# A change to a kernel

A Trainium2 kernel in raw Bass. Each change is traced through the code before it is run; then its result is given, and at the end why.

## The inputs

From the reference program:

~~~python
D_MODEL = 1024
BATCH = 1
SEQ = 512
DEPTH = 1
DEC_BATCH = 8
DEC_SEQ = 8
PAST_LEN = 4096
PAGE_SIZE = 128
N_META = 16
D_LRU = 1024
LRU_BLOCKS = 16
LRU_BW = D_LRU // LRU_BLOCKS
LRU_CONV = 4
LRU_C = 8.0
ML_HEADS = 4
D_ML = 1024
ML_DH = D_ML // ML_HEADS
MLSTM_CHUNK = 64
D_FF = 2816
FFN_CONV = 3
N_IN = D_LRU + 4 * D_ML + 2 * ML_HEADS + 2 * D_MODEL
EPS = 1e-6
kernel_name = "hawk_mlstm_parallel_gated_convffn_step"
~~~

The reference program's inputs, by name, type and shape:

~~~text
x_prompt: float32 [1, 512, 1024]
x_sample: float32 [8, 8, 1024]
state_lru_conv: float32 [1, 8, 3, 1024]
state_lru_h: float32 [1, 8, 1024]
state_mlstm_C: float32 [1, 8, 4, 256, 256]
state_mlstm_n: float32 [1, 8, 4, 256]
state_mlstm_m: float32 [1, 8, 4]
state_ffn_conv: float32 [1, 8, 2, 5632]
meta_tokens: float32 [16, 1024]
norm1_g: float32 [1, 1024]
w_in: float32 [1, 1024, 7176]
b_in: float32 [1, 7176]
lru_conv_w: float32 [1, 4, 1024]
lru_conv_b: float32 [1, 1024]
lru_w_r: float32 [1, 16, 64, 64]
lru_b_r: float32 [1, 1024]
lru_w_i: float32 [1, 16, 64, 64]
lru_b_i: float32 [1, 1024]
lru_lambda: float32 [1, 1024]
mlstm_head_g: float32 [1, 1024]
w_branch_a: float32 [1, 1024, 1024]
w_branch_b: float32 [1, 1024, 1024]
w_out: float32 [1, 1024, 1024]
norm2_g: float32 [1, 1024]
w_up: float32 [1, 1024, 5632]
ffn_conv_w: float32 [1, 3, 5632]
ffn_conv_b: float32 [1, 5632]
w_down: float32 [1, 2816, 1024]
final_g: float32 [1024]
~~~

## The kernel

This version passes the check below. Parts that the changes do not touch are left out, as marked.

~~~python
import numpy as np
import concourse.bass as bass
from concourse import mybir
from contextlib import ExitStack
F32 = mybir.dt.float32
F32R = mybir.dt.float32r
ALU = mybir.AluOpType
ACT = mybir.ActivationFunctionType
AX = mybir.AxisListType
ds = bass.ds
D = 1024
P = 128
KT = D // P
SEQ, META = 512, 16
TP = SEQ + META
NB, LS = 8, 8
# ... lines 17 to 21 left out
TD = T - META
# ... lines 23 to 25 left out
NS = NB + 1
HEADS, DH = 4, 256
LW, FW = 4, 3
FF = 2816
UPT = 2 * FF // P
# ... lines 31 to 46 left out
C_LC = (640, 768)
C_FC = 896
NROW = 15
COL_GROUPS = ((0, 8), (8, NROW))
ROWS = [128, 80, 116, 88, 44, 96, 96] + [88] * 8
# ... lines 52 to 55 left out
B_OUT = B_WB + 8
# ... lines 57 to 72 left out
for h_ in range(-1, HEADS):
# ... lines 74 to 90 left out
UH = UN // 2
# ... lines 92 to 97 left out
TW = TT * P
# ... lines 99 to 116 left out
T_WB = T_NEXT
T_OUT = T_WB + 8
# ... lines 119 to 124 left out
LINE = 256
SHIFT = 192
UP0 = FW - 1
US0 = UP0 + SEQ
UG = FW - 1 + LS
UW_F = US0 + UG * NS
CV_N = SEQ + UG * NB
NPAIR = UPT // 2
QK = KT // 2
QN = QK * P
QT = (TD + 2) // 2 + 1
QS = T - QT - M0
UH_F = SEQ + UP0 - QS
GROUP, LAG, GROUPS = 4, 5, 6
RING = 7
def group_size(g):
    return min(GROUP, NPAIR - GROUP * g)
def down_at(i):
    g, step = divmod(i - LAG, GROUP)
    return (g, 2 * step) if 0 <= g < GROUPS - 2 and i < NPAIR else None
def weight_order():
# ... lines 146 to 167 stand in the diff
        yield "D", g1, m
    for m in range(3, 8):
        yield "D", g0, m
        yield "D", g1, m
PIECES = tuple(weight_order())
UNIT = {key: n for n, key in enumerate(PIECES)}
DOWN = tuple(key for key in PIECES if key[0] == "D")
DOWN_AT = {key: n for n, key in enumerate(DOWN)}
QUARTER = {"B11": 0, "B21": 1, "T1": 2, "B22": 3, "T3": 4, "T2": 0, "T4": 1}
SUM_AT = {"T3": 1, "T1": 2, "T2": 3, "T4": 4}
X_FIRST = {"B11": 1, "T3": 2}
X_LATER = {"B21": 1, "T1": 2, "T2": 3, "T4": 4, "B22": 5}
def x_count(op, k):
    return 2 * k + X_FIRST[op] if op in X_FIRST else 2 * QK + 5 * k + X_LATER[op]
FINAL = 8 * (GROUPS - 2)
PE_ONCE = {name: n + 1 for n, name in enumerate(("rms_turned", "gate_psum", "gate_summed", "lc_done", "gt_done", "n_turned", "ssum_done", "fc_done"))}
ACT_ONCE = {name: n + 1 for n, name in enumerate(("rms_copied", "lam_exp", "gate_copied", "gate_evicted", "gate_exp", "lc_ready", "guard_ready", "n_ready", "frms", "fc_evicted"))}
def pair_in(i):
    return 32 * (i // 2 + 1)
def rounded(*key):
    return UNIT[key] + 1
def split_done(*key):
    return UNIT[key] + 1
def unit_done(*key):
    return T_FFN + UNIT[key] + 1
def down_out_count(n):
# ... lines 194 to 199 stand in the diff
    def __call__(self, ins):
        ins.then_inc(self.sem, 1)
        self.n += 1
        return ins
    def wait(self):
        self.eng.wait_ge(self.sem, self.base + self.n)
    def link(self, ins):
        self(ins)
        self.wait()
    def loop(self, first, last, per, body):
        start = self.n
        with self.eng.Fori(first, last) as i:
# ... lines 212 to 216 left out
def grouped(ap, g):
    return ap.rearrange("p (b l) -> p b l", l=g)
# ... lines 219 to 225 left out
def hybrid_layer(nc, a, o):
    w_in, b_in = a["w_in"][0], a["b_in"][0]
    ctx = ExitStack()
    with ctx:
        base = 16512
        def sb(name, shape, off, dt=F32):
            return nc.alloc_sbuf_tensor_at(name, shape, dt, offset=base + off)
        def sem(name):
            return ctx.enter_context(nc.semaphore(name))
# ... lines 235 to 259 left out
        SB = SB_HEAD
# ... lines 261 to 331 left out
        xdiff = sb("x_diff", [P, QT], o_h + 20 * QN + TB + 4 * QK * QT)
        rrow = sb("rms_row", [P, T], o_h + 81632)
        flast = sb("f_last", [P, UPT, 18], o_h + 81632)
        xfour = sb("x_four", [P, QT], o_h + 81632 + TB)
        rbc = sb("rstd", [P, T - M0], o_p + 512 * NROW + 1024 + 1024 + 8 * TW + 1312 - 1024)
        fout = sb("f_out", [18 * FC_SET, FC, P], o_c + 3 * TB)
        gh = [sb(f"gh{s}", [P, GROUP, TD], o_h + SB + LINE - 96 + 8 * GROUP * TD * s, F32R) for s in range(2)]
        gl = [sb(f"gl{s}", [P, GROUP, TD], o_h + SB + LINE - 96 + 8 * GROUP * TD * s + 4 * GROUP * TD, F32R) for s in range(2)]
        f_ring = 8 * QK * WS
        ring_at = [o_h + 63200 + f_ring * s if s < 4 else f_ring * (s - 4) for s in range(RING)]
        fhi = [sb(f"f_hi{s}", [P, QK * WS], ring_at[s], F32R) for s in range(RING)]
# ... lines 343 to 355 stand in the diff
        x_at = [r + 4 * QK * QT * n for n in range(12)] + [o_h + 40 * QN, o_p + 512 * NROW + 1024]
        assert x_at[11] + 4 * QK * QT <= o_b
        fxh = {op: sb(f"fx_{op}", [P, QK, QT], x_at[2 * n], F32R) for n, op in enumerate(x_ops)}
        fxl = {op: sb(f"fx_{op}_lo", [P, QK, QT], x_at[2 * n + 1], F32R) for n, op in enumerate(x_ops)}
# ... lines 360 to 387 left out
        cols = sb("cols", [P, NROW * P], o_p)
# ... lines 389 to 421 left out
        ring = ctx.enter_context(nc.psum_tensor("ring", [P, 2, 2, 512], F32))
        bank = ctx.enter_context(nc.psum_tensor("bank", [P, 4, 512], F32))
        wide = [ring[:, s].rearrange("p h t -> p (h t)") for s in range(2)]
# ... lines 425 to 432 left out
        def bank2(s):
            return bank[:, 2 * s:2 * s + 2].rearrange("p h t -> p (h t)")
# ... lines 435 to 440 left out
        def ring_bank(n):
            return ring[:, n % 4 // 2, n % 2]
        def turned(n):
            if n < 8:
                return ring_bank(n // 2)[:, SPLIT * (n % 2):SPLIT * (n % 2) + SPLIT]
            return ring_bank(n)[:, 0:T - SPLIT]
        def first_z(g):
# ... lines 448 to 460 stand in the diff
        fsum = late_ring[0][:, 0:2], late_ring[0][:, 512:512 + TT - 2]
        CUT = META + 2 * P
        w_loaded = [sem("w_loaded0"), sem("w_loaded1")]
        pair_loaded = [sem("pair_loaded0"), sem("pair_loaded1")]
        w_hi, w_lo, piece_rounded, piece_split = sem("w_hi"), sem("w_lo"), sem("piece_rounded"), sem("piece_split")
        tile_done, tile_evicted = sem("tile_done"), sem("tile_evicted")
# ... lines 467 to 499 left out
        hb_hi, hb_lo, m_done, m_hi, m_lo = (
            sem("hb_hi"), sem("hb_lo"), sem("m_done"), sem("m_hi"), sem("m_lo"))
# ... lines 502 to 509 stand in the diff
        fin_sq, fin_acc, fin_gain, fin_first, fin_last, fin_sum, fin_root, fin_rms, fin_turned = (
            sem("fin_sq"), sem("fin_acc"), sem("fin_gain"), sem("fin_first"), sem("fin_last"), sem("fin_sum"),
# ... lines 512 to 518 left out
        pe_once, act_once = sem("pe_once"), sem("act_once")
# ... lines 520 to 523 left out
        block = ctx.enter_context(nc.Block())
        @block.sync
        def _(sp):
# ... lines 527 to 541 left out
            def load_tile(dst, sems, i):
# ... lines 543 to 547 left out
                else:
                    sp.dma_start(dst[0:TAIL, i], xp[SEQ - TAIL:SEQ]).then_inc(sems[i], 16)
# ... lines 550 to 592 left out
            sp.wait_ge(act_once, ACT_ONCE["rms_copied"])
# ... lines 594 to 687 left out
            sp.wait_ge(tile_done, T_WA + 8)
# ... lines 689 to 708 left out
            def load_heads(h):
# ... lines 710 to 712 left out
                for j in range(2):
                    sp.dma_start(grouped(hb[:, 2 * h + j, N0:T], PAIR), late_pairs(rows_[:, j, N0:TW])).then_inc(ht_in, 16)
# ... lines 715 to 774 left out
            sp.wait_ge(act_once, ACT_ONCE["n_ready"])
            sp.dma_start(o["p_mlstm_n"].rearrange("l b h (i p) -> (l b h i) p", p=P), n_rows[0:8, :]).then_inc(n_out, 16)
            sp.dma_start(o["s_mlstm_n"].rearrange("l b h (i p) -> (l b h i) p", p=P), n_rows[8:72, :]).then_inc(n_out, 16)
# ... lines 778 to 784 stand in the diff
            def load_down(g, m):
                n = DOWN_AT["D", g, m]
                if n >= 2:
                    sp.wait_ge(piece_split, split_done(*DOWN[n - 2]))
# ... lines 789 to 799 left out
            sp.wait_ge(x2_lo, x_count("B22", QK - 1))
# ... lines 801 to 829 left out
            sp.wait_ge(act_once, ACT_ONCE["fc_evicted"])
# ... lines 831 to 836 left out
            sp.dma_start(y[0:TD - SEQ, TT - 1, 0:6 * P], ydram[SEQ:TD, 0:6 * P]).then_inc(y_in, 16)
# ... lines 838 to 840 left out
            for i in range(TT):
# ... lines 842 to 845 left out
                else:
                    sp.dma_start(ys, y[0:TD - SEQ, i]).then_inc(y_out, 16)
# ... lines 848 to 851 left out
        def _(pool):
# ... lines 853 to 855 left out
            st.wait()
# ... lines 857 to 863 left out
            st.wait()
# ... lines 865 to 868 left out
            st.wait()
# ... lines 870 to 876 left out
            st.wait()
            for j in range(1, 4):
                st(pool.memset(mask[2 * PAIR * j:2 * PAIR * j + PAIR, 1, :], NEG))
            st.wait()
            def lo(b, slot, n):
                pool.wait_ge(w_hi, b)
                pool.tensor_tensor(spaced(wlo[:, slot]), packed(stage[:, slot, 0:n]), spaced(whi[:, slot]).bitcast(F32),
                                   ALU.subtract).then_inc(w_lo, 1)
# ... lines 885 to 922 left out
        def _(act):
# ... lines 924 to 976 left out
            def columns(t, m0, m1):
                act.wait_ge(tile_done, t + 1)
                for m in range(m0, m1):
                    c0 = 0 if m else C_N2
                    ins = act.activation(cols[:, P * m + c0:P * m + ROWS[m]],
# ... lines 982 to 1177 left out
            def query_hi(h, c):
                act.wait_ge(qe_done, 6 * h + 2)
                act.activation(qh[c % 2][:, :, :], qe[:, :, P * c:P * c + P], ACT.Copy).then_inc(head_hi, 1)
            def state_hi(h, c):
                act.wait_ge(z_evicted, NZ * h + c + 1)
                act.activation(ch[:, :, :], cp[h % 2][:, :, :], ACT.Copy).then_inc(head_hi, 1)
# ... lines 1184 to 1207 left out
            act.wait_ge(tile_done, T_WB)
# ... lines 1209 to 1212 left out
            def wb_pair(i):
                for j in range(2):
# ... lines 1215 to 1219 left out
                    act.activation(flat(mh[:, ds(f, 1), M0:]), flat(merged[:, ds(f, 1), M0:]), ACT.Copy).then_inc(m_hi, 1)
            wb_pair(0)
            act.wait_ge(pe_once, PE_ONCE["n_turned"])
            act.activation(n_rows[:, :], by[0:72, 0:P], ACT.Copy).then_inc(act_once, 1)
# ... lines 1224 to 1226 left out
            def piece_hi(n):
# ... lines 1228 to 1236 left out
                if n >= RING:
                    act.wait_ge(tile_done, unit_done(*PIECES[n - RING]))
                act.activation(in_blocks(fhi[n % RING], key), packed(piece(key)), ACT.Copy).then_inc(piece_rounded, 1)
            def ahead(*key):
                if UNIT[key] + RING < len(PIECES):
                    piece_hi(UNIT[key] + RING)
            def gain(f):
                return cols[:, C_N2 + f:C_N2 + f + 1]
            def x_high(op, k, in_, f=None):
                act.activation(fxh[op][:, k], in_, ACT.Copy, scale=1.0 if f is None else gain(f)).then_inc(x2_hi, 1)
            act.wait_ge(m_lo, 8)
            for f in range(8):
                b, t, k_ = B_OUT + f, T_OUT + f, f % QK
# ... lines 1250 to 1274 left out
                elif f == 6:
                    piece_hi(2)
                    piece_hi(3)
            act.wait_ge(tile_done, T_OUT + 8)
            act.wait_ge(w_lo, B_FFN)
            for n in range(4, RING):
                if n == 5:
# ... lines 1282 to 1345 stand in the diff
                    act.wait_ge(fin_acc, m - 2)
                act.activation((facc if m == 0 else fsq[1 + m % 2])[:, META:T], resid[:, m, META:], ACT.Square
                               ).then_inc(fin_sq, 1)
                act.wait_ge(fin_sq, m + 1)
# ... lines 1350 to 1363 stand in the diff
            ahead("D", g1, 1)
            square(0)
            ahead("D", g1, 2)
            square(1)
            ahead("D", g0, 3)
            square(2)
            ahead("D", g1, 3)
            ahead("D", g0, 4)
            square(3)
            full = UPT // FC_SET
            rest = 18 * (UPT - FC_SET * full)
            act.wait_ge(pe_once, PE_ONCE["fc_done"])
            st(act.activation(flat(fout[:, 0:full]), bank2(0)[0:18 * FC_SET, 0:P * full], ACT.Copy))
            st.wait()
            act.activation(fout[0:rest, full], bank2(0)[0:rest, P * full:P * full + P], ACT.Copy
                           ).then_inc(act_once, 1)
# ... lines 1380 to 1391 left out
            for i in range(TT):
# ... lines 1393 to 1397 left out
                act.activation(y[0:n, i, 6 * P:D], final(i)[0:n], ACT.Copy, scale=rmsf[0:n, i:i + 1]).then_inc(y_act, 1)
        @block.vector
        def _(dve):
            st = Chain(dve, dve_step)
            stt, ts, tt, cpy = dve.scalar_tensor_tensor, dve.tensor_scalar, dve.tensor_tensor, dve.tensor_copy
            def mul_add(out, in0, scalar, in1, op0=ALU.mult, op1=ALU.add):
                return stt(out=out, in0=in0, scalar=scalar, in1=in1, op0=op0, op1=op1)
# ... lines 1405 to 1422 left out
            def xn_low(n):
                f, t0, t1 = job(n)
                dve.wait_ge(xn_hi, n + 1 if n >= 8 else n // 2 * 2 + 2)
                mul_add(xl[:, f, t0:t1], turned(n), cols[:, C_N1 + f:C_N1 + f + 1], xh[:, f, t0:t1].bitcast(F32),
                        ALU.mult, ALU.subtract).then_inc(xn_lo, 1)
# ... lines 1428 to 1431 left out
            def x_copy(n):
                f, t0, t1 = job(n)
                dve.wait_ge(tile_evicted, T_XN + n)
                cpy(x_raw[:, f, t0:t1], turned(n)).then_inc(tile_evicted, 1)
# ... lines 1436 to 1474 left out
            for g in range(2):
                hist = cols[:, C_LC[g]:C_LC[g] + 96].rearrange("p (b l f) -> p f b l", l=LW - 1, f=8)
# ... lines 1477 to 1491 left out
            def conv(f):
# ... lines 1493 to 1503 left out
            def first(ap):
                return ap[:, sam].rearrange("p (b l) -> p b l", l=LS)[:, :, 0]
            def before(ap):
# ... lines 1507 to 1673 left out
            for h in range(HEADS):
# ... lines 1675 to 1710 left out
                for c in range(TT):
# ... lines 1712 to 1822 left out
                    for j in range(2):
# ... lines 1824 to 1829 left out
                        mul_add(grouped(hb[:, f, N0:T], PAIR), late_pairs(bank2(j)[:, N0:TW]), gcol,
                                grouped(so[s][:, j, N0:T], PAIR), ALU.mult, ALU.mult).then_inc(head_done, 1)
# ... lines 1832 to 1836 left out
            tt(spaced(wlo[:, b % 2]), packed(stage[:, b % 2, 0:D]), spaced(whi[:, b % 2]).bitcast(F32), ALU.subtract).then_inc(w_lo, 1)
            def wb_pair(i):
                for j in range(2):
                    f, t = 2 * i + j, T_WB + 2 * i + j
                    g_, m_ = gbs[:, ds(f, 1), M0:], merged[:, ds(f, 1), M0:]
                    dve.wait_ge(tile_done, t + 1)
                    dve.wait_ge(tile_evicted, t)
                    tt(flat(g_), of(wide[(T_WB + j) % 2], M0), flat(g_), ALU.mult).then_inc(tile_evicted, 1)
                    dve.wait_ge(tile_evicted, t + 1)
                    tt(flat(m_), flat(m_), flat(g_), ALU.add).then_inc(m_done, 1)
# ... lines 1847 to 1863 left out
            dve.wait_ge(tile_evicted, T_OUT)
            def weight_sums(i):
                dve.wait_ge(pair_loaded[i % 2], pair_in(i))
                w = fst[i % 2]
                tt(w[:, 4], w[:, 3], w[:, 2], ALU.subtract).then_inc(t_done, 1)
                tt(w[:, 2], w[:, 2], w[:, 0], ALU.subtract).then_inc(t_done, 1)
            def weight_sum_two(i):
                w = fst[i % 2]
                dve.wait_ge(t_done, 4 * i + 2)
                dve.wait_ge(piece_split, split_done("B11", i))
                tt(w[:, 0], w[:, 2], w[:, 3], ALU.subtract).then_inc(t_done, 1)
            def weight_sum_four(i):
                w = fst[i % 2]
                dve.wait_ge(t_done, 4 * i + 3)
                dve.wait_ge(piece_split, split_done("B21", i))
                tt(w[:, 1], w[:, 1], w[:, 0], ALU.add).then_inc(t_done, 1)
# ... lines 1880 to 1883 left out
            def x_low(op, k, in_, f=None):
                dve.wait_ge(x2_hi, x_count(op, k))
                if f is None:
                    tt(fxl[op][:, k], in_, fxh[op][:, k].bitcast(F32), ALU.subtract).then_inc(x2_lo, 1)
                else:
                    mul_add(fxl[op][:, k], in_, gain(f), fxh[op][:, k].bitcast(F32), ALU.mult, ALU.subtract).then_inc(x2_lo, 1)
            st(dve.memset(rbc[:, :], 0.0))
            for f in range(8):
                t, k_ = T_OUT + f, f % QK
                one, two = halves_of(f)
                dve.wait_ge(x_rescaled, f + 1)
                dve.wait_ge(tile_done, t + 1)
                tt(resid[:, f, M0:], of(wide[t % 2], M0), resid[:, f, M0:], ALU.add).then_inc(tile_evicted, 1)
                dve.wait_ge(tile_evicted, t + 1)
                if f < QK:
                    tt(xdiff[:, :], one, two, ALU.subtract).then_inc(x2_sum, 1)
                    x_low("B11", k_, one, f)
                    x_low("T3", k_, xdiff[:, :], f)
                else:
                    n = QK + 3 * k_
                    dve.wait_ge(x2_hi, x_count("T3", k_))
                    mul_add(xsum[:, k_], two, gain(f), xsum[:, k_]).then_inc(x2_sum, 1)
                    dve.wait_ge(x2_sum, n + 1)
                    mul_add(xdiff[:, :], halves_of(k_)[0], gain(k_), xsum[:, k_], ALU.mult, ALU.subtract).then_inc(x2_sum, 1)
                    dve.wait_ge(x2_sum, n + 2)
                    mul_add(xfour[:, :], one, gain(f), xdiff[:, :]).then_inc(x2_sum, 1)
# ... lines 1910 to 1918 left out
                else:
                    st.wait()
                tt(rbc[:, :], rbc[:, :], xsq[:, :], ALU.add).then_inc(sq_added, 1)
# ... lines 1922 to 1925 left out
                elif f == 6:
                    weight_sum_two(0)
                    weight_sum_four(0)
            dve.wait_ge(sq_added, 8)
            dve.wait_ge(act_once, ACT_ONCE["frms"])
            st(dve.reciprocal(rbc[:, :], rbc[:, :]))
            def accumulate(m):
                dve.wait_ge(fin_sq, m + 1)
# ... lines 1934 to 2045 stand in the diff
                down_evict(GROUPS - 1, m)
                if m == 0:
# ... lines 2048 to 2050 left out
                    st.wait()
# ... lines 2052 to 2060 left out
            dve.wait_ge(tile_done, unit_done("D", GROUPS - 1, 7))
            for t0, t1 in ((META, CUT), (CUT, T)):
                tt(resid[:, 7, t0:t1], of_down(z, t0, t1), resid[:, 7, t0:t1], ALU.add).then_inc(fin_first, 1)
            for n, (t0, t1) in enumerate(((META, CUT), (CUT, T))):
                dve.wait_ge(fin_first, n + 1)
                ts(f7[:, t0:t1], resid[:, 7, t0:t1], cols[:, C_FG + 7:C_FG + 8], None, ALU.mult).then_inc(fin_last, 1)
            dve.wait_ge(fin_sq, 9)
            dve.wait_ge(fin_acc, 6)
            tt(facc[:, CUT:T], facc[:, CUT:T], fsq[2][:, CUT:T], ALU.add).then_inc(fin_acc, 1)
# ... lines 2070 to 2082 left out
        def _(pe):
# ... lines 2084 to 2097 left out
            def gemm(b, t, bslot, tslot, kn, xh_, xl_, wait_k=None, m0=M0):
                pe.wait_ge(w_lo, b + 1)
                begin(t)
                split_product(wide[tslot], bslot, kn, xh_, xl_, wait_k, m0=m0).then_inc(tile_done, 1)
            pe.wait_ge(const_done, 2)
            pe.wait_ge(n1_in, 16)
            pe.transpose(ring_bank(3)[:, 0:8], rows[0:8, 0, :], ident[0:8, 0:8]).then_inc(tile_done, 1)
# ... lines 2105 to 2108 left out
            def row_transposes(t, m0, m1):
# ... lines 2110 to 2112 left out
                last.then_inc(tile_done, 1)
# ... lines 2114 to 2140 left out
            def gate_sums():
                pe.wait_ge(gate_sel_ready, 1)
                pe.wait_ge(act_once, ACT_ONCE["gate_copied"])
# ... lines 2144 to 2204 left out
            def lru_gates(p):
# ... lines 2206 to 2221 left out
                for hf in range(2):
                    c_ = slice(UH * hf, UH * hf + UH)
# ... lines 2224 to 2272 left out
            for h in range(HEADS):
# ... lines 2274 to 2288 left out
                def values(c):
# ... lines 2290 to 2317 left out
                    def outer():
# ... lines 2319 to 2324 left out
                        if c < 4:
                            pe.wait_ge(head_lo, lows(h, "keys", c))
                            for ii in range(2):
                                c_ = slice(P * ii, P * ii + P)
# ... lines 2329 to 2410 left out
            for f in range(2, 8):
                t = T_WB + f
                gemm(B_WB + f, t, (B_WB + f) % 2, t % 2, KT, xh, xl)
                if f == 4:
                    pe.wait_ge(act_once, ACT_ONCE["n_ready"])
# ... lines 2416 to 2423 stand in the diff
                    if i == 0:
                        pe.wait_ge(x2_lo, x_count(op, kk))
                    for m, (w_, x_) in enumerate(((w, fxh[op]), (w, fxl[op]), (l, fxh[op]))):
                        last = pe.matmul(z[:, 0:QT], w_[:, kk * WS:kk * WS + P], x_[:, kk], start=first and kk == 0 and m == 0,
                                         stop=kk == QK - 1 and m == 2, skip_group_check=True)
                last.then_inc(tile_done, 1)
            def down_product(g, m):
                n, z, kn = UNIT["D", g, m], down_out(g, m), group_size(g)
                w, l = fhi[n % RING], flo[n % RING]
                pe.wait_ge(piece_split, split_done("D", g, m))
                first, last_ = g < GROUPS - 1, g != GROUPS - 2
                for kk in range(kn):
                    pe.wait_ge(g_lo, GROUP * g + kk + 1)
                    for o_, (w_, x_) in enumerate(((w, gh[g % 2]), (w, gl[g % 2]), (l, gh[g % 2]))):
                        for t0, t1 in ((META, HALF_D), (HALF_D, T)):
                            last = pe.matmul(of_down(z, t0, t1), w_[:, kk * WS:kk * WS + P], x_[:, kk, t0 - META:t1 - META],
                                             start=first and kk == 0 and o_ == 0, stop=last_ and kk == kn - 1 and o_ == 2,
                                             skip_group_check=True)
                last.then_inc(tile_done, 1)
# ... lines 2443 to 2508 stand in the diff
                                            flast[:, ft:ft + w_ // 18].rearrange("p f r -> p (f r)"), ident[:, :])
                    last.then_inc(pe_once, 1)
# ... lines 2511 to 2516 left out
            def turn_out(i, f):
                n = P if i < TT - 1 else TD - SEQ
# ... lines 2519 to 2522 left out
            pe.wait_ge(tile_evicted, down_out_count(FINAL + 7))
            sums(facc, range(2), stop=False)
            pe.wait_ge(fin_gain, 7)
            pe.wait_ge(act_once, ACT_ONCE["fc_evicted"])
# ... lines 2527 to 2564 left out
~~~

## The check

Each version is built for the chip and then run in the instruction-level simulator with its race detector on. The run must end, and the outputs must be finite and agree with the reference within bounds. A version can fail by a data race, a semaphore race, a deadlock, NaN or inf, wrong values, a read of memory that it has not written, or a refusal by the build. The simulator fills memory that was never written with NaN and refuses most reads of bytes that still belong to an earlier tile.

## Change 1, to the kernel above

~~~diff
--- before.py
+++ after.py
@@ -146,22 +146,20 @@
     for i in range(NPAIR):
         d = down_at(i)
         yield "B11", i
-        yield "B21", i
+        yield "T1", i
+        if d:
+            yield "D", *d
         if i:
             yield "T4", i - 1
-        if d:
-            yield "D", *d
         yield "T2", i
-        if i:
-            yield "B22", i - 1
-        yield "T1", i
+        yield "B21", i
+        yield "B22", i
         if d:
             yield "D", d[0], d[1] + 1
         yield "T3", i
     g0, g1 = GROUPS - 2, GROUPS - 1
     yield "D", g0, 0
     yield "T4", NPAIR - 1
-    yield "B22", NPAIR - 1
     yield "D", g0, 1
     yield "D", g0, 2
     for m in range(3):
@@ -194,6 +192,10 @@
     return T_FFN + n
 def parts(i, n):
     return 3 * i + n
+def added(i, block):
+    return 3 * i + {"C11": 1, "C12": 2, "C22": 3}[block]
+def scaled(i, block):
+    return 4 * i + {"C11": 1, "C12": 2, "C22": 3, "C21": 4}[block]
 class Chain:
     def __init__(self, eng, sem):
         self.eng, self.sem, self.base, self.n = eng, sem, 0, 0
@@ -343,13 +345,11 @@
         flo = [sb(f"f_lo{s}", [P, QK * WS], ring_at[s] + 4 * QK * WS, F32R) for s in range(RING)]
         r = f_ring * (RING - 4)
         up = sb("up", [P, 2, UW_F], r)
-        cv = sb("conv", [P, 2, CV_N + 4], r + 8 * UW_F)
-        r += 8 * UW_F + 8 * (CV_N + 4)
-        pr = sb("product", [P, TD], r)
-        r += 4 * TD
-        s_one, s_three = sb("sum_one", [P, QT], r), sb("sum_three", [P, QT], r + 1184)
-        s_two = [sb(f"sum_two{s}", [P, QT], r + 2 * 1184 + 1184 * s) for s in range(2)]
-        r += 4 * 1184
+        r += 8 * UW_F
+        s_one, s_two, s_five = sb("sum_one", [P, QT], r), sb("sum_two", [P, QT], r + 1184), sb("part_five", [P, QT], r + 2 * 1184)
+        r += 3 * 1184
+        gated = sb("gated", [P, CV_N], r)
+        r += 4 * CV_N + 5888
         dst = [sb(f"d_stage{s}", [P, QN], r + 4 * QN * s) for s in range(2)]
         r += 8 * QN
         x_ops = ("B11", "T3", "B21", "T1", "T2", "T4", "B22")
@@ -448,13 +448,18 @@
             return bank2(g)[:, SPLIT - BEGIN:] if g < RAW else wide[(T_U + g) % 2]
         def halves(m0):
             return (m0, HALF), (HALF, T)
-        acc_banks = ((bank[:, 0], bank[:, 1], bank[:, 2]), (bank[:, 3], ring[:, 0, 0], ring[:, 0, 1]))
-        def acc(i, c):
-            return acc_banks[i % 2][c]
+        pool_ = bank[:, :, :].rearrange("p h t -> p (h t)")
+        cv = (pool_[:, 0:CV_N], pool_[:, 2048 - CV_N:])
+        sample_product = pool_[:, CV_N:CV_N + TD - SEQ]
+        acc_a = (pool_[:, 1024 - QT:1024], pool_[:, 1024:1024 + QT])
+        acc_b, acc_c = ring[:, 0, 0, 0:QT], ring[:, 0, 1, 0:QT]
+        middle = pool_[:, 512:1536]
+        def acc(i, op):
+            return {"B21": acc_b, "T1": acc_c, "B22": acc_c}[op] if op in ("B21", "T1", "B22") else acc_a[i % 2]
         def down_out(g, m):
             if g < GROUPS - 2:
                 return wide[1]
-            return (wide[1], bank2(0), wide[0], bank2(1))[m % 4 if m < 7 else 0]
+            return (wide[1], wide[0], middle, wide[1], wide[0], bank2(1), wide[0], wide[1])[m]
         late_ring = wide
         def final(i):
             return bank[:, i, 0:2 * P] if i < 4 else late_ring[1][:, 0:2 * P]
@@ -502,8 +507,7 @@
         xsq_done, sq_added, x2_hi, x2_lo, x2_sum = (
             sem("xsq_done"), sem("sq_added"), sem("x2_hi"), sem("x2_lo"), sem("x2_sum"))
         d_loaded, t_done, part_copied = [sem("d_loaded0"), sem("d_loaded1")], sem("t_done"), sem("part_copied")
-        c11_added, c11_scaled, c12_added, c21_scaled, c22_added = (
-            sem("c11_added"), sem("c11_scaled"), sem("c12_added"), sem("c21_scaled"), sem("c22_added"))
+        sum_added, sum_scaled, val_conv, hist_done = sem("sum_added"), sem("sum_scaled"), sem("val_conv"), sem("hist_done")
         up_ready, tap_done = sem("up_ready"), sem("tap_done")
         gate_conv, gelu_done, prod_done, g_hi, g_lo = (
             sem("gate_conv"), sem("gelu_done"), sem("prod_done"), sem("g_hi"), sem("g_lo"))
@@ -778,7 +782,7 @@
             w_up, w_down = a["w_up"][0], a["w_down"][0]
             def load_pair(i):
                 if i >= 2:
-                    sp.wait_ge(piece_split, split_done("B22", i - 2))
+                    sp.wait_ge(piece_split, split_done("T4", i - 2))
                 for q0, c0 in ((0, P * i), (2, FF + P * i)):
                     sp.dma_start(fst[i % 2][:, q0:q0 + 2].rearrange("p q (k m) -> p (q k) m", m=P),
                                  w_up.rearrange("(k p) m -> p k m", p=P)[:, :, c0:c0 + P]).then_inc(pair_loaded[i % 2], 16)
@@ -1282,64 +1286,76 @@
                     act.wait_ge(pe_once, PE_ONCE["ssum_done"])
                     act.activation(rbc[:, :], of(wide[1], M0), ACT.Sqrt, scale=1.0 / D, bias=eps).then_inc(act_once, 1)
                 piece_hi(n)
-            def first_part(i):
+            hist = cols[:, C_FC:C_FC + P * NB].rearrange("p (b c) -> p b c", c=P)
+            def history(i, j):
+                ft = i + UPT // 2 * j
+                if i:
+                    act.wait_ge(gate_conv if j else val_conv, i)
+                act.activation(grouped(up[:, j, US0:UW_F - UG], UG)[:, :, 0:FW - 1], hist[:, :, ft:ft + UPT + 1:UPT], ACT.Copy
+                               ).then_inc(hist_done, 1)
+            def part_one(i):
                 act.wait_ge(tile_done, unit_done("B11", i))
                 if i:
-                    act.wait_ge(c11_scaled, i)
-                act.activation(s_one[:, 0:QS], acc(i, 0)[:, 0:QS], ACT.Copy).then_inc(part_copied, 1)
-            def second_part(i):
+                    act.wait_ge(sum_added, added(i - 1, "C11"))
+                act.activation(s_one[:, 0:QS], acc(i, "B11")[:, 0:QS], ACT.Copy).then_inc(part_copied, 1)
+            def part_five(i):
+                act.wait_ge(tile_done, unit_done("T1", i))
+                if i:
+                    act.wait_ge(sum_added, added(i - 1, "C22"))
+                act.activation(s_five[:, :], acc(i, "T1"), ACT.Copy).then_inc(part_copied, 1)
+            def part_two(i):
                 act.wait_ge(tile_done, unit_done("T2", i))
-                if i >= 2:
-                    act.wait_ge(up_ready, 2 * (i - 2) + 2)
-                act.activation(s_two[i % 2][:, 0:QS], acc(i, 0)[:, 0:QS], ACT.Copy).then_inc(part_copied, 1)
-            def third_part(i):
-                act.wait_ge(tile_done, unit_done("T3", i))
                 if i:
-                    act.wait_ge(up_ready, 2 * (i - 1) + 2)
-                act.activation(s_three[:, :], acc(i, 0)[:, 0:QT], ACT.Copy).then_inc(part_copied, 1)
+                    act.wait_ge(sum_added, added(i - 1, "C12"))
+                act.activation(s_two[:, 0:QS], acc(i, "T2")[:, 0:QS], ACT.Copy).then_inc(part_copied, 1)
             def first_tap(i, j):
                 ft = i + UPT // 2 * j
-                act.wait_ge(up_ready, 2 * i + j + 1)
+                act.wait_ge(up_ready, 2 * i + (1 if j else 2))
+                act.wait_ge(hist_done, 2 * i + 2)
                 if i:
-                    act.wait_ge(prod_done, i)
-                act.activation(cv[:, j, 0:CV_N], up[:, j, 0:CV_N], ACT.Identity,
+                    act.wait_ge(prod_done if j else g_lo, i)
+                act.activation(cv[j], up[:, j, 0:CV_N], ACT.Identity,
                                scale=cols[:, C_FCW[0] + ft:C_FCW[0] + ft + 1], bias=cols[:, C_FCB + ft:C_FCB + ft + 1]
                                ).then_inc(tap_done, 1)
             def gelu(i):
                 act.wait_ge(gate_conv, i + 1)
-                act.activation(cv[:, 1, 0:CV_N], cv[:, 1, 0:CV_N], ACT.Gelu_apprx_tanh).then_inc(gelu_done, 1)
+                act.activation(gated[:, 0:CV_N], cv[1], ACT.Gelu_apprx_tanh).then_inc(gelu_done, 1)
             def product_hi(i):
                 g, k_ = divmod(i, GROUP)
                 act.wait_ge(prod_done, i + 1)
                 if g >= 2:
                     act.wait_ge(tile_done, unit_done("D", g - 2, 7))
-                act.activation(gh[g % 2][:, k_], pr[:, :], ACT.Copy).then_inc(g_hi, 1)
+                act.activation(gh[g % 2][:, k_, 0:SEQ], cv[0][:, 0:SEQ], ACT.Copy).then_inc(g_hi, 1)
+                act.activation(gh[g % 2][:, k_, SEQ:], sample_product, ACT.Copy).then_inc(g_hi, 1)
+            history(0, 0)
+            history(0, 1)
             for i in range(NPAIR):
                 d = down_at(i)
-                first_part(i)
+                part_one(i)
                 ahead("B11", i)
+                if i:
+                    first_tap(i - 1, 1)
+                part_five(i)
+                ahead("T1", i)
+                if i:
+                    gelu(i - 1)
+                if d:
+                    ahead("D", *d)
+                if i:
+                    ahead("T4", i - 1)
+                    first_tap(i - 1, 0)
+                part_two(i)
+                ahead("T2", i)
                 ahead("B21", i)
                 if i:
-                    ahead("T4", i - 1)
-                if i >= 2:
-                    product_hi(i - 2)
-                if d:
-                    ahead("D", *d)
-                second_part(i)
-                if i:
-                    first_tap(i - 1, 0)
-                ahead("T2", i)
-                if i:
-                    ahead("B22", i - 1)
-                ahead("T1", i)
-                if i:
-                    first_tap(i - 1, 1)
+                    product_hi(i - 1)
+                ahead("B22", i)
                 if d:
                     ahead("D", d[0], d[1] + 1)
-                third_part(i)
                 ahead("T3", i)
                 if i:
-                    gelu(i - 1)
+                    history(i, 0)
+                    history(i, 1)
             def square(m):
                 act.wait_ge(tile_evicted, down_out_count(FINAL + m + 1))
                 if m >= 3:
@@ -1350,14 +1366,12 @@
                 act.activation(resid[:, m, META:], resid[:, m, META:], ACT.Copy,
                                scale=cols[:, C_FG + m:C_FG + m + 1]).then_inc(fin_gain, 1)
             i, g0, g1 = NPAIR - 1, GROUPS - 2, GROUPS - 1
+            first_tap(i, 1)
             ahead("D", g0, 0)
-            product_hi(i - 1)
+            gelu(i)
             ahead("T4", i)
             first_tap(i, 0)
-            ahead("B22", i)
-            first_tap(i, 1)
             ahead("D", g0, 1)
-            gelu(i)
             ahead("D", g0, 2)
             product_hi(i)
             ahead("D", g1, 0)
@@ -1934,112 +1948,106 @@
                 if m > 1:
                     dve.wait_ge(fin_acc, m - 1)
                 tt(facc[:, META:T], facc[:, META:T], fsq[1 + m % 2][:, META:T], ALU.add).then_inc(fin_acc, 1)
-            hist = cols[:, C_FC:C_FC + P * NB].rearrange("p (b c) -> p b c", c=P)
             rtwo = rbc[:, QS:]
             def sample_rows(U):
                 return grouped(U[:, US0:UW_F - UG], UG)
             def last_rows(i, j):
-                ft, U = i + UPT // 2 * j, up[:, j]
-                h_ = hist[:, :, ft:ft + UPT + 1:UPT]
-                st(tt(sample_rows(U)[:, :, 0:FW - 1], h_, h_, ALU.max))
                 st.wait()
-                cpy(flast[:, ft].rearrange("p (b l) -> p b l", l=2),
-                    grouped(U[:, US0 - 2:UW_F - 2], UG)[:, :, 0:2]).then_inc(up_ready, 1)
-            def first_sum(i):
+                cpy(flast[:, i + UPT // 2 * j].rearrange("p (b l) -> p b l", l=2),
+                    grouped(up[:, j, US0 - 2:UW_F - 2], UG)[:, :, 0:2]).then_inc(up_ready, 1)
+            def sum_one_one(i):
+                b = acc(i, "B21")[:, 0:QS]
                 dve.wait_ge(part_copied, parts(i, 1))
                 dve.wait_ge(tile_done, unit_done("B21", i))
-                tt(s_one[:, 0:QS], s_one[:, 0:QS], acc(i, 1)[:, 0:QS], ALU.add).then_inc(c11_added, 1)
-            def first_scaled(i):
-                dve.wait_ge(c11_added, i + 1)
-                st.wait()
-                tt(up[:, 0, 0:QS], s_one[:, 0:QS], rbc[:, 0:QS], ALU.mult).then_inc(c11_scaled, 1)
-            def third_scaled(i):
-                z = acc(i, 0)
-                dve.wait_ge(tile_done, unit_done("T4", i))
-                dve.wait_ge(c11_scaled, i + 1)
-                st(tt(up[:, 0, QS:US0], z[:, 0:UH_F], rtwo[:, 0:UH_F], ALU.mult))
-                tt(sample_rows(up[:, 0])[:, :, FW - 1:], grouped(z[:, UH_F:QT], LS), grouped(rtwo[:, UH_F:QT], LS), ALU.mult
-                   ).then_inc(c21_scaled, 1)
-                last_rows(i, 0)
-            def second_sum(i):
-                s_ = s_two[i % 2]
-                dve.wait_ge(part_copied, parts(i, 2))
+                tt(b, s_one[:, 0:QS], b, ALU.add).then_inc(sum_added, 1)
+                dve.wait_ge(sum_added, added(i, "C11"))
+                if i:
+                    dve.wait_ge(val_conv, i)
+                tt(up[:, 0, 0:QS], b, rbc[:, 0:QS], ALU.mult).then_inc(sum_scaled, 1)
+            def sum_one_two(i):
+                c = acc(i, "B22")[:, 0:QS]
+                dve.wait_ge(part_copied, parts(i, 3))
                 dve.wait_ge(tile_done, unit_done("B22", i))
-                tt(s_[:, 0:QS], s_[:, 0:QS], acc(i, 2)[:, 0:QS], ALU.add).then_inc(c12_added, 1)
-                dve.wait_ge(c12_added, i + 1)
-                st(tt(up[:, 1, 0:QS], s_[:, 0:QS], rbc[:, 0:QS], ALU.mult))
-                last_rows(i, 1)
-            def fourth_sum(i):
-                dve.wait_ge(part_copied, parts(i, 3))
-                dve.wait_ge(tile_done, unit_done("T1", i))
-                tt(s_three[:, :], s_three[:, :], acc(i, 2)[:, 0:QT], ALU.add).then_inc(c22_added, 1)
-                dve.wait_ge(c22_added, i + 1)
+                tt(c, s_two[:, 0:QS], c, ALU.add).then_inc(sum_added, 1)
+                dve.wait_ge(sum_added, added(i, "C12"))
                 if i:
                     dve.wait_ge(gate_conv, i)
-                st(tt(up[:, 1, QS:US0], s_three[:, 0:UH_F], rtwo[:, 0:UH_F], ALU.mult))
-                st(tt(sample_rows(up[:, 1])[:, :, FW - 1:], grouped(s_three[:, UH_F:], LS), grouped(rtwo[:, UH_F:QT], LS),
-                      ALU.mult))
+                tt(up[:, 1, 0:QS], c, rbc[:, 0:QS], ALU.mult).then_inc(sum_scaled, 1)
+            def second_half(i, j, z):
+                st(tt(up[:, j, QS:US0], z[:, 0:UH_F], rtwo[:, 0:UH_F], ALU.mult))
+                ins = tt(sample_rows(up[:, j])[:, :, FW - 1:], grouped(z[:, UH_F:QT], LS), grouped(rtwo[:, UH_F:QT], LS),
+                         ALU.mult)
+                ins.then_inc(sum_scaled, 1)
+                dve.wait_ge(sum_scaled, scaled(i, "C22" if j else "C21"))
+                last_rows(i, j)
+            def sum_two_two(i):
+                b = acc(i, "B21")
+                dve.wait_ge(part_copied, parts(i, 2))
+                dve.wait_ge(tile_done, unit_done("T3", i))
+                dve.wait_ge(sum_scaled, scaled(i, "C12"))
+                tt(b, s_five[:, :], acc(i, "T3"), ALU.add).then_inc(sum_added, 1)
+                dve.wait_ge(sum_added, added(i, "C22"))
+                second_half(i, 1, b)
+            def two_one(i):
+                dve.wait_ge(tile_done, unit_done("T4", i))
+                second_half(i, 0, acc(i, "T4"))
             def other_taps(i, j):
-                ft, U, c_ = i + UPT // 2 * j, up[:, j], cv[:, j, 0:CV_N]
+                ft, U, c_ = i + UPT // 2 * j, up[:, j], cv[j]
                 w = [cols[:, C_FCW[m] + ft:C_FCW[m] + ft + 1] for m in range(FW)]
-                dve.wait_ge(tap_done, 2 * i + j + 1)
+                dve.wait_ge(tap_done, 2 * i + (1 if j else 2))
                 st.link(mul_add(c_, U[:, 1:1 + CV_N], w[1], c_))
-                ins = mul_add(c_, U[:, 2:2 + CV_N], w[2], c_)
-                if j:
-                    ins.then_inc(gate_conv, 1)
-                else:
-                    st(ins)
+                mul_add(c_, U[:, 2:2 + CV_N], w[2], c_).then_inc(gate_conv if j else val_conv, 1)
+            def sample_conv(c_):
+                return bass.AP(c_.tensor, c_.offset + US0, [c_.ap[0], [UG, NB], [1, LS]])
             def product(i):
                 dve.wait_ge(gelu_done, i + 1)
-                if i:
-                    dve.wait_ge(g_lo, i)
+                dve.wait_ge(val_conv, i + 1)
+                st(tt(grouped(sample_product, LS), sample_conv(cv[0]), sample_conv(gated[:, :]), ALU.mult))
                 st.wait()
-                st(tt(grouped(pr[:, SEQ:TD], LS), grouped(cv[:, 0, US0:US0 + UG * NB], UG)[:, :, 0:LS],
-                      grouped(cv[:, 1, US0:US0 + UG * NB], UG)[:, :, 0:LS], ALU.mult))
-                tt(pr[:, 0:SEQ], cv[:, 0, 0:SEQ], cv[:, 1, 0:SEQ], ALU.mult).then_inc(prod_done, 1)
+                tt(cv[0][:, 0:SEQ], cv[0][:, 0:SEQ], gated[:, 0:SEQ], ALU.mult).then_inc(prod_done, 1)
             def product_lo(i):
                 g, k_ = divmod(i, GROUP)
-                dve.wait_ge(g_hi, i + 1)
-                tt(gl[g % 2][:, k_], pr[:, :], gh[g % 2][:, k_].bitcast(F32), ALU.subtract).then_inc(g_lo, 1)
+                dve.wait_ge(g_hi, 2 * i + 1)
+                st(tt(gl[g % 2][:, k_, 0:SEQ], cv[0][:, 0:SEQ], gh[g % 2][:, k_, 0:SEQ].bitcast(F32), ALU.subtract))
+                st.wait()
+                dve.wait_ge(g_hi, 2 * i + 2)
+                tt(gl[g % 2][:, k_, SEQ:], sample_product, gh[g % 2][:, k_, SEQ:].bitcast(F32), ALU.subtract).then_inc(g_lo, 1)
             def down_evict(g, m):
                 dve.wait_ge(tile_done, unit_done("D", g, m))
                 tt(resid[:, m, META:], of_down(down_out(g, m), META), resid[:, m, META:], ALU.add).then_inc(tile_evicted, 1)
             for i in range(NPAIR):
-                d = down_at(i)
-                if i >= 2:
-                    product(i - 2)
+                d, before = down_at(i), down_at(i - 1)
+                if before:
+                    down_evict(before[0], before[1] + 1)
                 if i:
-                    third_scaled(i - 1)
+                    sum_two_two(i - 1)
                 else:
                     st.wait()
-                first_sum(i)
-                if i >= 2:
-                    product_lo(i - 2)
+                if i:
+                    weight_sum_four(i)
                 if i + 1 < NPAIR:
                     weight_sums(i + 1)
                 if i:
-                    other_taps(i - 1, 0)
-                first_scaled(i)
-                if i + 1 < NPAIR:
-                    weight_sum_two(i + 1)
+                    other_taps(i - 1, 1)
                 if d:
                     down_evict(*d)
                 if i:
-                    second_sum(i - 1)
+                    two_one(i - 1)
                 if i + 1 < NPAIR:
-                    weight_sum_four(i + 1)
+                    weight_sum_two(i + 1)
                 if i:
-                    other_taps(i - 1, 1)
-                if d:
-                    down_evict(d[0], d[1] + 1)
-                fourth_sum(i)
+                    other_taps(i - 1, 0)
+                sum_one_one(i)
+                if i:
+                    product(i - 1)
+                sum_one_two(i)
+                if i:
+                    product_lo(i - 1)
             i = NPAIR - 1
-            product(i - 1)
-            third_scaled(i)
-            product_lo(i - 1)
+            sum_two_two(i)
+            other_taps(i, 1)
+            two_one(i)
             other_taps(i, 0)
-            second_sum(i)
-            other_taps(i, 1)
             product(i)
             product_lo(i)
             for m in range(7):
@@ -2416,8 +2424,8 @@
             for f in range(8):
                 gemm(B_OUT + f, T_OUT + f, (B_OUT + f) % 2, (T_OUT + f) % 2, KT, mh, ml,
                      None if f else lambda kk: pe.wait_ge(m_lo, kk + 1))
-            def up_product(op, i, c, first=True):
-                n, z = UNIT[op, i], acc(i, c)
+            def up_product(op, i, first):
+                n, z = UNIT[op, i], acc(i, op)
                 w, l = fhi[n % RING], flo[n % RING]
                 pe.wait_ge(piece_split, split_done(op, i))
                 for kk in range(QK):
@@ -2443,66 +2451,55 @@
             for i in range(NPAIR):
                 d = down_at(i)
                 if i >= 2:
-                    pe.wait_ge(c21_scaled, i - 1)
-                up_product("B11", i, 0)
-                if i >= 2:
-                    pe.wait_ge(c11_added, i - 1)
-                elif i == 1:
-                    pe.wait_ge(tile_evicted, T_OUT + 8)
-                up_product("B21", i, 1)
+                    pe.wait_ge(sum_scaled, scaled(i - 2, "C21"))
+                up_product("B11", i, True)
                 if i == 0:
                     pe.wait_ge(sq_added, 8)
                     for t0, t1 in halves(M0):
                         last = pe.matmul(of(wide[1], t0, t1), ones[:, :], rbc[:, t0 - M0:t1 - M0], start=True, stop=True)
                     last.then_inc(pe_once, 1)
-                if i:
-                    pe.wait_ge(part_copied, parts(i - 1, 3))
-                    up_product("T4", i - 1, 0, False)
+                    pe.wait_ge(tile_evicted, T_OUT + 8)
+                else:
+                    pe.wait_ge(sum_scaled, scaled(i - 1, "C12"))
+                up_product("T1", i, True)
                 if d:
                     if d == (0, 0):
                         pe.wait_ge(act_once, ACT_ONCE["frms"])
                     else:
                         pe.wait_ge(tile_evicted, down_out_count(8 * d[0] + d[1]))
                     down_product(*d)
+                if i:
+                    pe.wait_ge(sum_added, added(i - 1, "C22"))
+                    up_product("T4", i - 1, False)
                 pe.wait_ge(part_copied, parts(i, 1))
-                up_product("T2", i, 0, False)
+                up_product("T2", i, False)
                 if i:
-                    pe.wait_ge(c22_added, i)
-                    up_product("B22", i - 1, 2, False)
-                if i >= 2:
-                    pe.wait_ge(c12_added, i - 1)
-                up_product("T1", i, 2)
+                    pe.wait_ge(sum_scaled, scaled(i - 1, "C22"))
+                up_product("B21", i, True)
+                pe.wait_ge(part_copied, parts(i, 2))
+                up_product("B22", i, False)
                 if d:
                     pe.wait_ge(tile_evicted, down_out_count(8 * d[0] + d[1] + 1))
                     down_product(d[0], d[1] + 1)
-                pe.wait_ge(part_copied, parts(i, 2))
-                up_product("T3", i, 0, False)
+                pe.wait_ge(part_copied, parts(i, 3))
+                up_product("T3", i, False)
             i, g0, g1 = NPAIR - 1, GROUPS - 2, GROUPS - 1
             pe.wait_ge(tile_evicted, down_out_count(FINAL))
             down_product(g0, 0)
-            pe.wait_ge(part_copied, parts(i, 3))
-            up_product("T4", i, 0, False)
-            pe.wait_ge(c22_added, i + 1)
-            up_product("B22", i, 2, False)
-            pe.wait_ge(c21_scaled, i)
-            pe.wait_ge(c11_added, i)
+            pe.wait_ge(sum_added, added(i, "C22"))
+            up_product("T4", i, False)
+            pe.wait_ge(sum_scaled, scaled(i, "C22"))
             down_product(g0, 1)
-            pe.wait_ge(c11_added, i + 1)
-            pe.wait_ge(c12_added, i + 1)
+            pe.wait_ge(sum_scaled, scaled(i, "C21"))
             down_product(g0, 2)
             for m in range(3):
                 down_product(g1, m)
             for m in range(3, 8):
-                if m == 3:
-                    pe.wait_ge(c21_scaled, i + 1)
-                elif m == 5:
-                    pe.wait_ge(act_once, ACT_ONCE["fc_evicted"])
-                else:
-                    pe.wait_ge(tile_evicted, down_out_count(FINAL + (m - 3 if m < 7 else 5)))
+                pe.wait_ge(tile_evicted, down_out_count(FINAL + (1, 2, 3, 5, 4)[m - 3]))
                 down_product(g0, m)
                 down_product(g1, m)
                 if m == 3:
-                    pe.wait_ge(tile_evicted, down_out_count(FINAL + 2))
+                    pe.wait_ge(tile_evicted, down_out_count(FINAL + 3))
                     for n in range(FC):
                         ft, w_ = FC_SET * n, 18 * min(FC_SET, UPT - FC_SET * n)
                         last = pe.transpose(bank2(0)[0:w_, P * n:P * n + P],
~~~

### Trace

1. The diff, hunk by hunk.
 - `weight_order`: order becomes B11, T1, D, T4(i-1), T2, B21, B22, D, T3.
 - `added`, `scaled`: counts for `sum_added` and `sum_scaled`.
 - SBUF: `conv`, `product`, `sum_three` and one `sum_two` go; `part_five` and `gated` come.
 - PSUM: `cv`, `sample_product`, `acc_a`, `acc_b`, `acc_c`, `middle`; new `down_out` table.
 - Semaphores: five c-semaphores become `sum_added`, `sum_scaled`, `val_conv`, `hist_done`.
 - `load_pair` waits for T4(i-2).
 - ACT: `history`, `part_one/five/two`, taps into PSUM, gelu into `gated`, two copies in `product_hi`.
 - DVE: new sums, taps, product and loop order.
 - PE: new order and waits, tail included.

2. Sizes. QT = 578//2+1 = 290. For the sample part z[UH_F:QT] to hold 64 columns, UH_F = 226, so QS = 288 and M0 = 14. US0 = 514, UW_F = 604, CV_N = 592. SBUF: old 4832+4768+2304+4736 = 16640; new 4832+3552+2368+5888 = 16640. The following `dst` keeps its address.

3. PSUM columns of the four-bank `bank` tensor. `cv[0]` = 0..591: bank 0 and 80 columns of bank 1. `sample_product` = 592..655, bank 1. `acc_a[0]` = 734..1023, bank 1. `acc_a[1]` = 1024..1313, bank 2. `cv[1]` = 1456..2047: 80 columns of bank 2 and all of bank 3. No bytes overlap, and each matmul output stays in one bank. But banks 1 and 2 now hold a PE accumulator beside ACT/DVE data.

4. Do the counts match? ACT increments `part_copied` as one, five, two: 3i+1, 3i+2, 3i+3. PE waits 1 for T2, 2 for B22, 3 for T3, matching. DVE adds C11(i), C12(i), then C22(i) at the next trip: 3i+1, 3i+2, 3i+3. `sum_scaled` gives C11, C12, C22, C21 = 4i+1..4i+4. `up_ready` is gate first, and `first_tap` waits `2 * i + (1 if j else 2)`. All agree.

5. Are DVE operands legal? `tt(b, s_one..., b)`, `tt(b, s_five, acc T3)`, the taps (U in SBUF, c_ in PSUM), the products (`gated` in SBUF) and `product_lo` (gh in SBUF) each have one PSUM tensor input. The Trainium skill on PSUM allows at most one; the outputs in PSUM are F32. Legal.

6. Is `up` written whole and in time? The halves write 0..513 and sample columns past the first two of each group; `history` writes 514+10k and 515+10k, k = 0..7. The taps read up to 593. `last_rows` reads 512+10k and 513+10k, disjoint from history. `history` of trip i waits `val_conv`/`gate_conv` i, and `first_tap` waits `hist_done` 2i+2. Closed by those waits.

7. Are `cv` and `gated` reused safely by bytes? `first_tap(i, 0)` waits `g_lo` i, behind all readers of `cv[0]` and, through `val_conv`, of `sample_product`. `first_tap(i, 1)` waits `prod_done` i, behind gelu(i-1). The `g_hi` waits 2i+1 and 2i+2 order both low parts. Bytes are ordered.

8. Is there a cycle? Trips without D have seven pieces, so `ahead` supplies each key's successor one trip earlier. Trips with D have nine: B21(i) comes with the second D of trip i-1, T1(i) with T4(i-2), whose wait for `weight_sums(i)` is met in DVE trip i-1. `load_pair(i)` waits T4(i-2), issued in trip i-2. No cycle in the loop. In the prologue B21(0) moves from unit 1 to 3, and `weight_sum_four(0)` at f == 6 now needs unit 3 split; ACT issues pieces 2 and 3 at its f == 6, after `weight_sum_two(0)`. The splitting lines are left out, so the pool side stays undecided.

9. Tail, i = 21. D(4,1) in wide[0] waits scaled C22, freeing acc_b and acc_c. `middle` waits scaled C21, freeing `acc_a`. m = 3..7 wait evictions of m = 0, 1, 2, 4, 3; m = 6 reuses wide[0] from 4 and m = 7 wide[1] from 3. The transposes into bank2(0) wait FINAL+3. By bytes this holds, subject to `of_down`, whose body is left out.

10. Are different engines kept out of one bank? Take even i, say 2. PE runs T2(2) into `acc_a[0]`, bank 1, after `part_copied` parts(2,1) = 7 and its split. ACT queues `first_tap(1, 0)` before `part_two(2)`; it writes `cv[0]`, columns 512..591 of bank 1, after `up_ready` 4. PE's T2(2) waits neither `tap_done` nor `val_conv`, so the matmul and the tap touch bank 1 with nothing between them. T2's piece was issued in the previous trip, so its split orders nothing here.

11. Does a later wait part them? DVE `other_taps(1, 0)` reads and writes `cv[0]` twice. ACT `part_two(2)` reads bank 1 after T2(2), without waiting for `val_conv` 2. T3(2) waits only parts(2,3) = 9 and its split. So PE-DVE and ACT-DVE pairs are also open. For `cv[1]`: T4(1) writes bank 2 while `other_taps(1, 1)` or gelu(1) uses it; T4 waits only its split and added C22(1) = 6, which comes before the taps.

12. The last trip repeats it: D(4,2) writes `middle` in banks 1 and 2 after scaled C21(21) = 88. DVE follows that increment with `last_rows`, `other_taps(21, 0)` and product(21), all touching bank 1. No PE wait covers them.

13. Is sharing at disjoint columns allowed? The Trainium skill on PSUM says two engines in the same bank and quadrant at once collide even at disjoint columns, and that guards must be by bank. All these operands span 128 partitions, so quadrants do not separate them. The old `acc` used whole banks, and the printed `xn_low` waits `n // 2 * 2 + 2`, until ACT has finished both halves of a shared bank, which fits a by-bank discipline.

14. Weighing. Byte order, counts, operands and SBUF space hold on the printed lines. The fault met first is the bank sharing of `acc_a` and `cv` in the pair loop, from the first pairs onward; `middle` repeats it in the tail. The prologue wait for unit 3 is a lesser doubt about a hang. The forecast is a PSUM bank conflict; the doubt is that a detector comparing only bytes would find nothing here.

Verdict before the run: it fails with a data race (chance of passing: 42 in 100).

### Result

The version failed with a data race.

~~~text
PsumBankConflict: PSUM bank conflict (core 0): Activation WRITE(bank) and the earlier PE WRITE(bank) both use PSUM bank 6, partitions 0-31, and nothing orders them: the earlier instruction is PE instruction #4589 and engine Activation is only synchronized with PE instructions through #4553.
Prior Instruction I-11777 :  PE Matmult out=[dt.float32@bank_set+1024:[[2048, 128], [1, 290]]] in=[dt.float32r@fx_T2_167_set+870:[[1160, 128], [1, 290]], dt.float32r@f_lo2_151_set+432:[[576, 128], [1, 128]]] start_tensor_calc=False stop_tensor_calc=True tile_size=(128, 128) tile_position=(0, 0)  update:S[tile_done]++1
Current Instruction I-2610 : ACT Activation wait:S[hist_done]>=2 out=[dt.float32@bank_set+1456:[[2048, 128], [1, 592]]] in=[dt.float32@up_156_set+604:[[1208, 128], [1, 592]], dt.float32@cols_188_set+342:[[1920, 128], [1, 1]], dt.float32@cols_188_set+406:[[1920, 128], [1, 1]], 0] func=ActivationFunctionType.Identity  update:S[tap_done]++1
~~~

## Trying a fix

Steps 10 and 11 found it. Bank 6 is `bank[:, 2]`: PE #4589, `T2` of pair 1, writes `acc_a[1]` at `bank_set+1024`; ACT I-2610, `first_tap(0, 1)`, writes `cv[1]` from 1456. The accumulators and `middle` need banks holding no convolution data.

~~~diff
--- before.py
+++ after.py
@@ -350,5 +350,6 @@
         r += 3 * 1184
         gated = sb("gated", [P, CV_N], r)
-        r += 4 * CV_N + 5888
+        gate_cv = sb("gate_conv_sum", [P, CV_N], r + 4 * CV_N)
+        r += 8 * CV_N + 3520
         dst = [sb(f"d_stage{s}", [P, QN], r + 4 * QN * s) for s in range(2)]
         r += 8 * QN
@@ -450,9 +451,9 @@
             return (m0, HALF), (HALF, T)
         pool_ = bank[:, :, :].rearrange("p h t -> p (h t)")
-        cv = (pool_[:, 0:CV_N], pool_[:, 2048 - CV_N:])
+        cv = (pool_[:, 0:CV_N], gate_cv[:, :])
         sample_product = pool_[:, CV_N:CV_N + TD - SEQ]
-        acc_a = (pool_[:, 1024 - QT:1024], pool_[:, 1024:1024 + QT])
+        acc_a = (bank[:, 2, 0:QT], bank[:, 3, 0:QT])
         acc_b, acc_c = ring[:, 0, 0, 0:QT], ring[:, 0, 1, 0:QT]
-        middle = pool_[:, 512:1536]
+        middle = bank2(1)
         def acc(i, op):
             return {"B21": acc_b, "T1": acc_c, "B22": acc_c}[op] if op in ("B21", "T1", "B22") else acc_a[i % 2]
~~~

`cv[0]` and `sample_product` keep banks 4 and 5, the accumulators get 6 and 7, and `cv[1]` takes 2368 of the 5888 spare bytes, so `dst` stays put. `middle` waits scaled C21, and m = 5 waits FINAL + 3, its eviction. The two product copies split at column 512, a bank edge. Existing waits cover each bank. The risk is a left-out tensor over the spare bytes or a later fault hidden so far; passing is more likely. Chance of passing: 77 in 100.

The patched version passed the check.

The run confirms that, in the simulator, separate banks for `acc_a` and `middle` clear the conflict. The patched version was not run on a chip. The patch cures the fault and adds no wait. It gives up the gate convolution in PSUM, which takes 2368 bytes of SBUF as `gate_cv`; `cv[0]` and `sample_product` stay in PSUM. The edits passed together, so none is proven alone. Left-out lines did not upset the SBUF placement.

## Why change 1 failed

The deciding rule, in the message and the Trainium skill's PSUM page, is ordering by bank and quadrant, not by bytes. Before the change, `acc` used whole banks and `conv` was in SBUF, so no tap shared a bank with an accumulator. A chip would be harmed when the accesses overlap: the page gives `PSUM_COLLISION` and mostly dropped ScalarE writes, even at disjoint columns.

The trace in hindsight. The forecast was right. Steps 3 and 13 decided it. Steps 10 and 11 traced sibling pairs, T2(2) with `first_tap(1, 0)` and T4(1) with the gate taps; the reported pair comes one trip earlier.

Step 8, "Trips without D have seven pieces": trip 0 has six, B11, T1, T2, B21, B22, T3. Its placing of B21(i) and T1(i) in trips with D fails for the first of them, trip 5, since trip 4 has no D: B21(5) comes with B22(4), and T1(5) with T1(4). Step 12, "all touching bank 1": `last_rows` reads `up` and writes `flast`, both SBUF; `other_taps` and the sample product do touch bank 1.

The result settles the doubt in step 14 about a detector comparing only bytes. The failing run stopped before the `middle` conflict of step 12; the patched version removes it by using `bank2(1)`. Step 8's pool side and step 9's `of_down` rested on left-out lines; the patched version ran to the end and passed with both.

To carry over. When a change moves elementwise buffers into PSUM beside matmul accumulators, list each buffer's banks, including the spill of any buffer that crosses a 512-column boundary, and require that accesses by different engines to a shared bank and quadrant are ordered, even where the columns are disjoint.
